# A change to a kernel

A Trainium2 kernel in Tile for eight cores. Each change is traced through the code before it is run; then its result is given, and at the end why.

## The inputs

From the reference program:

~~~python
D_MODEL = 1024
BATCH = 1
SEQ = 512
DEPTH = 1
D_MIX = D_MODEL
D_HG = D_MIX // 2
HG_HEAD_DIM = 128
HG_HEADS = D_HG // HG_HEAD_DIM
D_RG = D_MIX - D_HG
RG_BLOCKS = 8
RG_BLOCK_DIM = D_RG // RG_BLOCKS
RG_CONV_W = 4
RG_CONV_LEFT = RG_CONV_W // 2
RG_C = 8.0
D_FF = 2816
CHUNK = 64
EPS = 1e-6
N_MOD = 9
IN_COLS = 5 * D_HG + 2 * D_RG
kernel_name = "hymba_hgrn2_rglru_macaron_adaln"
~~~

The reference program's inputs, by name, type and shape, before any split over the cores:

~~~text
x: bfloat16 [1, 512, 1024]
c: bfloat16 [1, 1024]
w_ada: bfloat16 [1, 1024, 9216]
b_ada: bfloat16 [1, 9216]
ffn1_norm: bfloat16 [1, 1024]
ffn1_w1: bfloat16 [1, 1024, 2816]
ffn1_w3: bfloat16 [1, 1024, 2816]
ffn1_w2: bfloat16 [1, 2816, 1024]
mix_norm: bfloat16 [1, 1024]
w_in: bfloat16 [1, 1024, 3584]
hg_lb_fwd: bfloat16 [2, 512]
hg_lb_bwd: bfloat16 [2, 512]
hg_out_norm: bfloat16 [1, 128]
rg_conv_w: bfloat16 [1, 4, 512]
rg_conv_b: bfloat16 [1, 512]
rg_wa_fwd: bfloat16 [1, 8, 64, 64]
rg_ba_fwd: bfloat16 [1, 512]
rg_wx_fwd: bfloat16 [1, 8, 64, 64]
rg_bx_fwd: bfloat16 [1, 512]
rg_lam_fwd: bfloat16 [1, 512]
rg_wa_bwd: bfloat16 [1, 8, 64, 64]
rg_ba_bwd: bfloat16 [1, 512]
rg_wx_bwd: bfloat16 [1, 8, 64, 64]
rg_bx_bwd: bfloat16 [1, 512]
rg_lam_bwd: bfloat16 [1, 512]
w_out: bfloat16 [1, 1024, 1024]
ffn2_norm: bfloat16 [1, 1024]
ffn2_w1: bfloat16 [1, 1024, 2816]
ffn2_w3: bfloat16 [1, 1024, 2816]
ffn2_w2: bfloat16 [1, 2816, 1024]
final_norm: bfloat16 [1024]
~~~

## The kernel

This version passes the check below. Parts that the changes do not touch are left out, as marked.

~~~python
import numpy as np
import ml_dtypes
from concourse import mybir
import concourse.bass as bass
F32 = mybir.dt.float32
BF = mybir.dt.bfloat16
U8 = mybir.dt.uint8
AF = mybir.ActivationFunctionType
OP = mybir.AluOpType
ET = mybir.EngineType
G8 = [list(range(8))]
EPS = 1e-6
# ... lines 13 to 15 left out
LNEXP = "natural_log_exp_and_others"
EXPTH = "exp_and_others"
# ... lines 18 to 31 left out
def _tables():
    i = np.arange(128)
# ... lines 34 to 36 left out
    s64, t64 = (i % 64)[:, None], np.arange(64)[None, :]
    X64 = s64 ^ t64
    for d in (0, 1):
        le = (u <= t) if d == 0 else (u >= t)
        cols = []
        for lv in range(LV):
            m = 1 << lv
            bit = ((t & m) != 0) ^ bool(d)
            cols.append((X < m) & (le == bit))
        cols.append(le)
        cols.append(~le)
# ... lines 48 to 58 stand in the diff
            m = 1 << lv
            strict = (s64 < t64) if d == 0 else (s64 > t64)
            mk.append((X64 >= m) & (X64 < 2 * m) & strict)
        mk.append(np.broadcast_to((i < 64)[:, None] if d == 0 else (i >= 64)[:, None], (128, 64)))
        ms.append(np.concatenate([c.astype(np.uint8) for c in mk], 1))
    return np.stack(fl).astype(NPBF), np.stack(ms)
def _static():
    i = np.arange(128)
    ident = (i[:, None] == i[None, :]).astype(np.float32)
    dup = ((i[:, None] % 64) == (i[None, :] % 64)).astype(np.float32)
    return np.concatenate([ident, dup, np.ones((128, 128), np.float32)], 1).astype(NPBF)
def kernel(tc, ins, outs):
    with tc.manual_schedule(engines={ET.Activation, ET.PE, ET.DVE, ET.SP, ET.Pool}):
        _body(tc, ins, outs)
def _body(tc, ins, outs):
    nc = tc.nc
    V, S, P, T, Q = nc.vector, nc.scalar, nc.gpsimd, nc.tensor, nc.sync
    out = outs[0]
    tabs_np, mask_np = _tables()
    ntab = tabs_np.shape[2]
    tabs_d = nc.inline_tensor(tabs_np, name="tabs")
    mask_d = nc.inline_tensor(mask_np, name="msk")
    stat_d = nc.inline_tensor(_static(), name="stat")
# ... lines 82 to 92 stand in the diff
                T.matmul(d[:], lhsT=rhs[:, 0:128], rhs=rhs, start=True, stop=True)
        kp = lambda ap: ap.rearrange("(k p) c -> p k c", p=128)
        rows = lambda ap: ap.rearrange("(j p) -> j p", p=128)
        zer = sb.tile([128, 512], BF, name="zer")
        st1 = sb.tile([32, 128], BF, name="st1")
        st2 = sb.tile([64, 128], BF, name="st2")
        V.memset(st1[:], 0.0)
        V.memset(zer[:], 0.0)
        V.memset(st2[:], 0.0)
        stat = sb.tile([128, 384], BF, name="stat")
        ident, dup, ones = stat[:, 0:128], stat[:, 128:256], stat[:, 256:384]
        x_sb = sb.tile([128, 4, 1024], BF, name="x_sb")
        for j in range(4):
            Q.dma_start(out=x_sb[:, j, :], in_=ins["x"][0, j * 128:(j + 1) * 128, :])
        S.dma_start(out=stat[:], in_=stat_d[:, :])
        S.dma_start(out=st1[0:8, :], in_=rows(ins["c"][0]))
        S.dma_start(out=st1[8:16, :], in_=rows(ins["ffn1_norm"][0]))
        pid = Q.partition_id()
        head = pid // 2
        dr = pid % 2
        Q.dma_start(out=st1[16:18, :], in_=rows(ins["b_ada"][0, bass.ds(pid * 256, 256)]))
        wadaA = sb.tile([128, 8, 256], BF, name="wadaA")
        Q.dma_start(out=wadaA[:], in_=kp(ins["w_ada"][0])[:, :, bass.ds(pid * 256, 256)])
        xo = sb.tile([64, 1024], BF, name="xo")
        w1, w3, w2 = [None, None], [None, None], [None, None]
        def load_ffn(n, gate=None):
# ... lines 119 to 122 left out
            if gate is not None:
                for w in (w1[n], w3[n], w2[n]):
                    V.tensor_copy(w[0:1, 0, 0:1], gate)
            r1, r3 = kp(ins[f + "w1"][0]), kp(ins[f + "w3"][0])
            for k in (slice(0, 4), slice(4, 8)):
                if n == 0 and k.start:
                    yield
                Q.dma_start(out=w1[n][:, k, :], in_=r1[:, k, :])
                Q.dma_start(out=w3[n][:, k, :], in_=r3[:, k, :])
            Q.dma_start(out=w2[n][:, 0:2, :], in_=kp(ins[f + "w2"][0, 0:256]))
            Q.dma_start(out=w2[n][0:96, 2, :], in_=ins[f + "w2"][0, 256:352])
        loads1 = load_ffn(0)
        next(loads1)
        Q.dma_start(out=st2[0:7, :], in_=rows(ins["b_ada"][0, bass.ds(pid * 896 + 2048, 896)]))
        Q.dma_start(out=st2[33:35, :], in_=ins["hg_lb_fwd"][:, bass.ds(head * 128, 128)])
        Q.dma_start(out=st2[35:37, :], in_=ins["hg_lb_bwd"][:, bass.ds(head * 128, 128)])
        gates = [(P if j == 2 or i == 0 and j == 1 else Q, st2[37 + j:38 + j, 64 * i:64 * i + 64], ins["rg_%s_%s" % (nm, d)][0:1, :])
                 for i, d in enumerate(("fwd", "bwd")) for j, nm in enumerate(("ba", "bx", "lam"))]
        for eng, o, i in gates:
            if eng is Q:
                Q.dma_start(out=o, in_=i)
        pool_small = [(o, i) for eng, o, i in gates if eng is P]
        mhalf = sb.tile([128, 1], F32, name="mhalf")
        epst = sb.tile([128, 2], F32, name="epst")
        P.memset(mhalf[:], -0.5)
        P.memset(epst[:, 0:1], EPS)
        P.memset(epst[:, 1:2], 1e-18)
        P.dma_start(out=st2[8:16, :], in_=rows(ins["mix_norm"][0]))
        P.dma_start(out=st2[16:24, :], in_=rows(ins["ffn2_norm"][0]))
        P.dma_start(out=st2[24:32, :], in_=rows(ins["final_norm"]))
        P.dma_start(out=st2[32:33, :], in_=ins["hg_out_norm"][0:1, :])
        for a in (0, 64):
            P.dma_start(out=st2[40:44, a:a + 64], in_=ins["rg_conv_w"][0])
            P.dma_start(out=st2[44:45, a:a + 64], in_=ins["rg_conv_b"][0:1, :])
        def mods_mm(w, ntile, name):
            pm = psum("pm" + name)
            for j in range(ntile):
                for k in range(8):
                    T.matmul(pm[:, j:j + 1], lhsT=w[:, k, j * 128:(j + 1) * 128], rhs=cs[:, k:k + 1],
                             start=(k == 0), stop=(k == 7))
            return pm
        def mods_send(pm, ntile, bias, name):
            mine = sb.tile([128, ntile], F32, name="mm" + name)
            V.tensor_tensor(mine[:], pm[:, 0:ntile], bias, OP.add)
            ev = sb.tile([128, 8, ntile], F32, name="me" + name)
            with tc.collective(replica_groups=G8, shared_outs=[ev[:]], sems=1, stream="m" + name) as cc:
                inc = cc.remote_dma_broadcast_einops(ev[:], mine[:], remote_sem=cc.sems[0], repeat="R p f -> S p R f")
                cc.wait_inc(cc.sems[0], inc, acquire=[ev[:]])
# ... lines 171 to 175 left out
        def square(j):
            scr = wk.tile([128, 1024], BF, name="scr")
            xj = x_sb[:, j, :]
            if j != 1:
                S.activation(scr[:], xj, AF.Square, accum_out=ssq[:, j:j + 1])
            else:
                V.scalar_tensor_tensor(scr[:], xj, 1.0, xj, OP.mult, OP.mult, accum_out=ssq[:, j:j + 1])
        def rstd(j):
            V.tensor_scalar(mse[:, j:j + 1], ssq[:, j:j + 1], 1.0 / 1024, EPS, OP.mult, OP.add)
            P.tensor_tensor(rst[:, j:j + 1], mse[:, j:j + 1], mhalf[:, 0:1], OP.pow)
            if j != 1:
                o, i = pool_small.pop()
                P.dma_start(out=o, in_=i)
        def scale(j):
            xj = x_sb[:, j, :]
            V.tensor_scalar(xj, xj, rst[:, j:j + 1], None, OP.mult)
        def turn(j):
            pt = psum("pt%d" % j, BF, (128, 8, 128))
            for k in range(8):
                T.transpose(pt[:, k, :], x_sb[:, j, k * 128:(k + 1) * 128], ident)
# ... lines 196 to 198 left out
        S.preload_act_table_set(SILUSET)
        warm(8, zer[:])
# ... lines 201 to 203 left out
        p1 = psum("pst1", BF, (128, 32))
        T.transpose(p1[:], st1[:], ident[0:32, 0:32])
        rstd(1)
        scale(0)
# ... lines 208 to 214 left out
        scale(1)
        pt0 = turn(0)
        pt1 = turn(1)
        place(0, pt0, 0, 8, S.copy)
        scale(2)
        rstd(3)
        place(1, pt1, 0, 8, V.tensor_copy)
        scale(3)
        pt2 = turn(2)
        warm(1, zer[:])
        pm = mods_mm(wadaA, 2, "a")
        place(2, pt2, 0, 8, S.copy)
        mineA, evA = mods_send(pm, 2, v1[:, 16:18], "a")
        pt3 = turn(3)
        warm(2, zer[:])
        V.tensor_copy(w1[0][0:1, 4, 0:1], mineA[0:1, 0:1])
        V.tensor_copy(w3[0][0:1, 4, 0:1], mineA[0:1, 0:1])
        place(3, pt3, 0, 4, V.tensor_copy)
        place(3, pt3, 4, 8, S.copy)
        ga1 = sb.tile([128, 8], F32, name="ga1")
        V.scalar_tensor_tensor(ga1[:], evA[:, 8:16], 1.0, v1[:, 8:16], OP.add, OP.mult)
# ... lines 236 to 246 stand in the diff
        Q.dma_start(out=xo[:], in_=ins["x"][0, bass.ds(pid * 64, 64), :])
        wadaB = sb.tile([128, 8, 896], BF, name="wadaB", tag="wbig")
        Q.dma_start(out=wadaB[:], in_=kp(ins["w_ada"][0])[:, :, bass.ds(pid * 896 + 2048, 896)])
        win = sb.tile([128, 8, 512], BF, name="win")
# ... lines 251 to 258 stand in the diff
        msk = sb.tile([128, 8, 64], U8, name="msk")
        Q.dma_start(out=msk[:].rearrange("p l t -> p (l t)"), in_=mask_d.rearrange("d p c -> p d c")[:, bass.ds(dr, 1), :].rearrange("p d c -> p (d c)"))
        for tl, nm in ((wa, "wa"), (wx, "wx")):
            Q.dma_start(out=tl[0:64, 0:64], in_=ins["rg_%s_fwd" % nm][0, 0])
            Q.dma_start(out=tl[64:128, 64:128], in_=ins["rg_%s_bwd" % nm][0, 0])
        Q.dma_start(out=win[:, :, 256:384], in_=winr[:, :, bass.ds(head * 128 + 1536, 128)])
        Q.dma_start(out=wg[:], in_=winr[:, :, 2048:2560])
        h1 = sb.tile([128, 8, 512], BF, name="h1", tag="hev")
        for k in range(8):
            if k % 3 == 1:
                S.activation(h1[:, k, :], xT[:, k, :], AF.Identity, scale=ga1[:, k:k + 1], bias=evA[:, k:k + 1])
            else:
                V.tensor_scalar(h1[:, k, :], xT[:, k, :], ga1[:, k:k + 1], evA[:, k:k + 1], OP.mult, OP.add)
# ... lines 272 to 274 left out
        def ffn_up(n, rhs, ksplit, mid=None):
            hid = sb.tile([128, 3, 512], BF, name="hid%d" % n, tag="hid")
            acc = [(psum("pa"), psum("pb")) for _ in MT]
            def mm(mi, which, k):
                m0, mw = MT[mi]
                w = (w1, w3)[which][n]
                T.matmul(acc[mi][which][0:mw, :], lhsT=w[:, k, m0:m0 + mw], rhs=rhs(k), start=(k == 0), stop=(k == 7))
# ... lines 282 to 285 left out
            for mi, (m0, mw) in enumerate(MT):
# ... lines 287 to 293 left out
                if mi == 1 and mid is not None:
                    mid()
            return hid
        def ffn_down(n, hid, extra=None):
            rcv = [sb.tile([128, 8, b - a, 64], BF, name="yrcv%d%d" % (n, a), tag="yrcv%d" % a) for a, b in PC]
            snd = [sb.tile([128, b - a, 512], BF, name="ysnd%d%d" % (n, a), tag="ysnd%d" % a) for a, b in PC]
            with tc.collective(replica_groups=G8, shared_outs=[r[:] for r in rcv], sems=len(PC), stream="y") as cc:
                incs = []
                pys = {}
                def mm(dt, k):
                    if dt not in pys:
                        pys[dt] = psum("py")
                    mw = MT[k][1]
                    T.matmul(pys[dt][:], lhsT=w2[n][0:mw, k, dt * 128:(dt + 1) * 128], rhs=hid[0:mw, k, :],
# ... lines 308 to 311 left out
                for q, (a, b) in enumerate(PC):
                    for dt in range(a, b):
# ... lines 314 to 316 left out
                        if dt == 7:
                            V.tensor_copy(to[:, 0:256], py[:, 0:256])
                            S.copy(to[:, 256:512], py[:, 256:512])
                        elif dt in (2, 4, 6):
                            S.copy(to, py[:])
# ... lines 322 to 324 left out
                            extra(dt)
                    incs.append(cc.remote_dma_broadcast_einops(rcv[q][:], snd[q][:], remote_sem=cc.sems[q],
                                                               rearrange="R p d (S t) -> S p R d t"))
                for q in range(len(PC)):
                    cc.wait_inc(cc.sems[q], incs[q], acquire=[rcv[q][:]])
            return rcv
        def ffn_sums(rcv):
            for q, (a, b) in enumerate(PC):
                pr = psum("pr", F32, (128, (b - a) * 64))
# ... lines 334 to 340 stand in the diff
            pss = ps1.tile([128, 64], F32, name="po")
# ... lines 342 to 357 stand in the diff
            rs = sb.tile([128, 64], F32, name="rs" + name)
            S.activation(rs[:], ms[:], AF.Exp, scale=-0.5)
            return xnew, xg, rs
        def norm_gather(xg, rs, sh, name):
            ho = sb.tile([128, 8, 64], BF, name="ho" + name, tag="ho")
            ev = sb.tile([128, 8, 8, 64], BF, name="hev" + name, tag="hev")
            tmp = sb.tile([128, 8, 64], BF, name="htmp" + name, tag="htmp")
            with tc.collective(replica_groups=G8, shared_outs=[ev[:]], sems=len(AGP), stream="h") as cc:
                incs = []
                for i, (a, b) in enumerate(AGP):
                    n = b - a
                    V.tensor_tensor(tmp[:, a:b, :], xg[:, a:b, :], rs[:].unsqueeze(1).broadcast_to([128, n, 64]), OP.mult)
                    V.tensor_tensor(ho[:, a:b, :], tmp[:, a:b, :], sh[:, a:b].unsqueeze(2).broadcast_to([128, n, 64]), OP.add)
                    incs.append(cc.remote_dma_broadcast_einops(ev[:, a:b], ho[:, a:b, :], remote_sem=cc.sems[i],
                                                               repeat="R p d t -> S p d R t"))
                for i, (a, b) in enumerate(AGP):
                    cc.wait_inc(cc.sems[i], incs[i], acquire=[ev[:, a:b]])
            return ho, ev[:].rearrange("p d r t -> p d (r t)")
        v2 = sb.tile([128, 45], F32, name="v2")
        xcur = sb.tile([128, 8, 64], F32, name="x0T", tag="xres0")
        hb = sb.tile([128, 2], F32, name="hb")
        gnh = sb.tile([128, 1], F32, name="gnh")
        lbd = sb.tile([128, 2], F32, name="lbd")
        cdiag = sb.tile([128, 4, 128], BF, name="cdiag")
        tb = lambda i, n=1: tabs[:, i * 128:(i + n) * 128]
        def mid():
            p2 = psum("pst2", BF, (128, 64))
            T.transpose(p2[:], st2[:], ident[0:64, 0:64])
            V.tensor_copy(v2[:], p2[:, 0:45])
            pxo = psum("pxo", BF, (128, 512))
            for k in range(8):
                T.transpose(pxo[:, k * 64:(k + 1) * 64], xo[:, k * 128:(k + 1) * 128], ident[0:64, 0:64])
            V.tensor_copy(xcur[:].rearrange("p d t -> p (d t)"), pxo[:])
# ... lines 391 to 398 stand in the diff
        nlam = sb.tile([128, 1], F32, name="nlam")
        S.activation(nlam[:], v2[:, 39:40], AF.Softplus, scale=-1.0)
        S.preload_act_table_set(LNEXP)
        lbe_ = sb.tile([128, 2], F32, name="lbe_")
        S.activation(lbe_[:], lbd[:], AF.Exp)
        lbs = sb.tile([128, 2], F32, name="lbs")
        lb = sb.tile([128, 1], F32, name="lb")
        c2 = sb.tile([128, 2], F32, name="c2")
# ... lines 407 to 412 stand in the diff
                V.tensor_scalar(hsn[:, 1:2], nlam[:, 0:1], 4.0, None, OP.mult)
                V.tensor_scalar(lbe_[:], lbe_[:], 1.0, None, OP.add)
# ... lines 415 to 420 stand in the diff
                V.tensor_scalar(nc4[:], lb[:], 0.25, -0.25, OP.mult, OP.add)
            elif dt == 7:
                V.tensor_scalar(gm[:, 3, :], evB[:, 0:8], 0.5, None, OP.mult)
# ... lines 424 to 444 stand in the diff
        for _ in load_ffn(1, gate=hv[0:1, 7, 0:1]):
            pass
        def proj(c0, name):
            pp = psum(name)
            for k in range(8):
                T.matmul(pp[:], lhsT=win[:, k, c0:c0 + 128], rhs=hv[:, k, :], start=(k == 0), stop=(k == 7))
            return pp
        flat = lambda t: t[:].rearrange("p c v -> p (c v)")
        osnd = [sb.tile([128, 512], BF, name="osnd%d" % i) for i in range(2)]
        rc = [sb.tile([128, 8, 64], BF, name="orcv%d" % i) for i in range(2)]
        with tc.collective(replica_groups=G8, shared_outs=[r[:] for r in rc], sems=2, stream="o") as cc:
            incs = {}
            def send(i):
# ... lines 458 to 471 stand in the diff
                        ks = slice(c * 128 + h * 64, c * 128 + h * 64 + 64)
                        qs = slice(c * 128 + g * 64, c * 128 + g * 64 + 64)
                        T.matmul(pS[h * 64:(h + 1) * 64, c * 64:(c + 1) * 64], lhsT=get_k[:, ks], rhs=get_q[:, qs],
                                 start=True, stop=True)
                return pS
            mb = lambda i: msk[:, i, :].unsqueeze(1).broadcast_to([128, 4, 64])
# ... lines 478 to 493 stand in the diff
                if lv == 6:
# ... lines 495 to 668 stand in the diff
        def wo(dt, half):
# ... lines 670 to 693 stand in the diff
        hid2 = ffn_up(1, lambda k: hv3[:, k, :], 4)
        S.preload_act_table_set(LNEXP)
        rcv = ffn_down(1, hid2)
        xcur, xg, rs = residual(xcur, ffn_sums(rcv), gm[:, 2, :], v2[:, 24:32], "3")
        xfb = sb.tile([128, 8, 64], BF, name="xfb")
        fin = sb.tile([128, 512], BF, name="fin")
        fe = sb.tile([128, 8, 512], BF, name="fe", tag="fe")
        with tc.collective(replica_groups=G8, shared_outs=[fe[:]], sems=2, stream="f") as cc:
            incs = []
            for i in range(2):
                pf_ = psum("pfin", BF, (128, 256))
                for hf in range(2):
                    a = hf * 4 + i * 2
                    V.tensor_tensor(xfb[:, a:a + 2, :], xg[:, a:a + 2, :], rs[:].unsqueeze(1).broadcast_to([128, 2, 64]), OP.mult)
                    for d in range(2):
                        T.transpose(pf_[hf * 64:(hf + 1) * 64, d * 128:(d + 1) * 128], xfb[:, a + d, :], ident)
                V.tensor_copy(fin[:, i * 256:(i + 1) * 256], pf_[:])
                incs.append(cc.remote_dma_broadcast_einops(fe[:, :, i * 256:(i + 1) * 256], fin[:, i * 256:(i + 1) * 256],
                                                           remote_sem=cc.sems[i], repeat="R p f -> S p R f"))
            for i in range(2):
                cc.wait_inc(cc.sems[i], incs[i], acquire=[fe[:, :, i * 256:(i + 1) * 256]])
        ov = out[0].rearrange("(r t) (h f) -> h t r f", t=64, h=2)
        for i in range(2):
            cs_ = slice(i * 256, (i + 1) * 256)
            Q.dma_start(out=ov[0][:, :, cs_], in_=fe[0:64, :, cs_])
            S.dma_start(out=ov[1][:, :, cs_], in_=fe[64:128, :, cs_])
~~~

## The check

Each version is built for the chip and then run in the instruction-level simulator with its race detector on. The run must end, and the outputs must be finite and agree with the reference within bounds. A version can fail by a data race, a semaphore race, a deadlock, NaN or inf, wrong values, a read of memory that it has not written, or a refusal by the build. The simulator fills memory that was never written with NaN and refuses most reads of bytes that still belong to an earlier tile. Tile gives a tile its slot at its first write; tiles of one tag take their slots in the order in which the code first writes them, while other ready work may be reordered; a deadlock over slots is found when the kernel is built.

## Change 1, to the kernel above

~~~diff
--- before.py
+++ after.py
@@ -48,11 +48,9 @@
         e = np.arange(64)
         for a in (0, 1):
             pl = np.zeros((128, 128), np.float32)
-            pl[e + 64 * a, e + 64 * d] = 1
+            pl[e + 64 * a, e + 64 * d] = 0.5
             cols.append(pl)
-        pg = np.zeros((128, 128), np.float32)
-        pg[e, e + 64 * d] = 0.5
-        cols.append(pg)
+        cols.append((i // 64 == 1 - d)[:, None])
         fl.append(np.concatenate([c.astype(np.float32) for c in cols], 1))
         mk = [X64 == 0]
         for lv in range(LV - 1):
@@ -82,11 +80,17 @@
     with (
         tc.sbuf_pool(name="sb", bufs=1) as sb,
         tc.sbuf_pool(name="wk", bufs=2) as wk,
-        tc.psum_pool(name="ps", bufs=7) as ps,
+        tc.psum_pool(name="psp", bufs=3) as psp,
+        tc.psum_pool(name="pse", bufs=2) as pse,
+        tc.psum_pool(name="pss", bufs=2) as pss_,
         tc.psum_pool(name="ps1", bufs=1) as ps1,
     ):
-        def psum(name="p", dt=F32, shape=(128, 512)):
-            return ps.tile(list(shape), dt, name=name, tag="p")
+        ring = [0]
+        def psum(name="p", dt=F32, shape=(128, 512), pool=None):
+            if pool is None:
+                pool = (psp, pse, pss_, psp, pse, pss_, psp)[ring[0] % 7]
+                ring[0] += 1
+            return pool.tile(list(shape), dt, name=name, tag="p")
         def warm(n, rhs):
             d = ps1.tile([128, 512], F32, name="po")
             for _ in range(n):
@@ -236,11 +240,12 @@
         wa = sb.tile([128, 128], BF, name="wa")
         wx = sb.tile([128, 128], BF, name="wx")
         rxp = sb.tile([128, 516], BF, name="rxp")
-        V0 = sb.tile([128, 4, 128], BF, name="V0")
-        V1 = sb.tile([128, 4, 128], BF, name="V1")
+        VV = sb.tile([128, 4, 128], BF, name="VV")
+        f3 = sb.tile([128, 3, 512], BF, name="f3")
         Sin = sb.tile([128, 4, 128], BF, name="Sin")
-        for t in (wa, wx, rxp, V0, V1, Sin):
+        for t in (wa, wx, rxp, Sin):
             P.memset(t[:], 0.0)
+        P.memset(f3[:, 1, :], 1.0)
         vdr = V.partition_id() % 2
         for _ in loads1:
             pass
@@ -251,8 +256,8 @@
         wg = sb.tile([128, 8, 512], BF, name="wg")
         winr = kp(ins["w_in"][0])
         Q.dma_start(out=win[:, :, 128:256], in_=winr[:, :, bass.ds(dr * 512 + head * 128 + 512, 128)])
-        Q.dma_start(out=win[:, :, 384:448], in_=winr[:, :, bass.ds(pid * 64 + 3072, 64)])
-        Q.dma_start(out=win[:, :, 448:512], in_=winr[:, :, bass.ds(pid * 64 + 2560, 64)])
+        Q.dma_start(out=win[:, :, bass.ds(dr * 64 + 384, 64)], in_=winr[:, :, bass.ds(pid * 64 + 3072, 64)])
+        Q.dma_start(out=win[:, :, bass.ds(448 - dr * 64, 64)], in_=winr[:, :, bass.ds(pid * 64 + 2560, 64)])
         Q.dma_start(out=win[:, :, 0:128], in_=winr[:, :, bass.ds(head * 128, 128)])
         tabs = sb.tile([128, ntab], BF, name="tabs")
         Q.dma_start(out=tabs[:], in_=tabs_d.rearrange("d p c -> p d c")[:, bass.ds(dr, 1), :].rearrange("p d c -> p (d c)"))
@@ -334,7 +339,7 @@
                 for r in range(8):
                     T.matmul(pr[:], lhsT=ident, rhs=rcv[q][:, r].rearrange("p d t -> p (d t)"), start=(r == 0), stop=(r == 7))
                 yield a, b, pr
-        def residual(xold, sums, gate, ga, name):
+        def residual(xold, sums, gate, ga, name, lag=1):
             xnew = sb.tile([128, 8, 64], F32, name="x" + name, tag="xres" + name[-1])
             xg = sb.tile([128, 8, 64], F32, name="xg" + name, tag="xg")
             sq = wk.tile([128, 8, 64], BF, name="sq")
@@ -342,16 +347,17 @@
             def ss(a, b):
                 for d in range(a, b):
                     T.matmul(pss[:], lhsT=ones, rhs=sq[:, d, :], start=(d == 0), stop=(d == 7))
-            last = None
+            late = []
             for a, b, pr in sums:
-                if last:
-                    ss(*last)
-                last = (a, b)
+                if len(late) >= lag:
+                    ss(*late.pop(0))
+                late.append((a, b))
                 for d in range(a, b):
                     V.scalar_tensor_tensor(xnew[:, d, :], pr[:, (d - a) * 64:(d - a + 1) * 64], gate[:, d:d + 1],
                                            xold[:, d, :], OP.mult, OP.add)
                 S.activation(sq[:, a:b, :], xnew[:, a:b, :], AF.Square)
-            ss(*last)
+            for ab in late:
+                ss(*ab)
             V.tensor_tensor(xg[:], xnew[:], ga.unsqueeze(2).broadcast_to([128, 8, 64]), OP.mult)
             ms = wk.tile([128, 64], F32, name="ms")
             S.activation(ms[:], pss[:], AF.Ln, scale=1.0 / 1024, bias=epst[:, 0:1])
@@ -391,8 +397,6 @@
             V.tensor_scalar(hb[:], v2[:, 37:39], 0.5, None, OP.mult)
             V.tensor_scalar(gnh[:], v2[:, 32:33], 0.5, None, OP.mult)
             V.tensor_tensor(lbd[:], v2[:, 33:36:2], v2[:, 34:37:2], OP.subtract)
-            for j in range(4):
-                V.tensor_scalar(cdiag[64:128, j, :], dup[64:128, :], v2[64:128, 40 + j:41 + j], None, OP.mult)
         hid = ffn_up(0, lambda k: h1[:, k, :], 4, mid)
         pm = mods_mm(wadaB, 7, "b")
         _, evB = mods_send(pm, 7, v2[:, 0:7], "b")
@@ -407,6 +411,8 @@
         nc4 = sb.tile([128, 1], F32, name="nc4")
         hsn = sb.tile([128, 2], F32, name="hsn")
         gm = sb.tile([128, 4, 8], F32, name="gm")
+        rxm = sb.tile([128, 1], F32, name="rxm")
+        cwm = sb.tile([128, 4], F32, name="cwm")
         def extra(dt):
             if dt == 1:
                 V.tensor_scalar(hsn[:, 0:1], nlam[:, 0:1], -4.0, None, OP.mult)
@@ -415,6 +421,8 @@
             elif dt == 3:
                 V.reciprocal(lbs[:], lbe_[:])
                 V.tensor_copy(lb[:], lbs[:, bass.ds(vdr, 1)])
+                V.tensor_copy(rxm[:], tabs[:, 1408:1409])
+                V.tensor_scalar(cwm[:], v2[:, 40:44], rxm[:], None, OP.mult)
             elif dt == 5:
                 V.tensor_scalar(c2[:, 0:1], lb[:], -0.5, 0.5, OP.mult, OP.add)
                 V.tensor_scalar(c2[:, 1:2], lb[:], -0.25, 0.25, OP.mult, OP.add)
@@ -424,21 +432,14 @@
                 V.scalar_tensor_tensor(gm[:, 0, :], evB[:, 16:24], 1.0, v2[:, 8:16], OP.add, OP.mult)
                 V.scalar_tensor_tensor(gm[:, 1, :], evB[:, 40:48], 1.0, v2[:, 16:24], OP.add, OP.mult)
                 V.tensor_scalar(gm[:, 2, :], evB[:, 48:56], 0.5, None, OP.mult)
+            if dt in (4, 6):
+                for j in (dt - 4, dt - 3):
+                    V.tensor_scalar(cdiag[:, j, :], dup, cwm[:, j:j + 1], None, OP.mult)
         rcv = ffn_down(0, hid, extra)
         xcur, xg, rs = residual(xcur, ffn_sums(rcv), gm[:, 3, :], gm[:, 0, :], "1")
         S.preload_act_table_set(EXPTH)
-        warm(2, zer[:])
+        warm(6, zer[:])
         ho, hv = norm_gather(xg, rs, evB[:, 8:16], "2")
-        pgo = psum("pgo", F32, (128, 256))
-        for h in range(4):
-            for k in range(8):
-                T.matmul(pgo[:, h * 64:(h + 1) * 64], lhsT=wg[:, k, h * 128:(h + 1) * 128], rhs=ho[:, k, :],
-                         start=(k == 0), stop=(k == 7))
-        gth2 = sb.tile([128, 256], F32, name="gth2")
-        S.activation(gth2[:], pgo[:], AF.Tanh, scale=0.5)
-        sg = sb.tile([128, 4, 64], F32, name="sg")
-        V.scalar_tensor_tensor(sg[:].rearrange("p h t -> p (h t)"), gth2[:], 1.0, pgo[:], OP.add, OP.mult)
-        V.tensor_scalar(sg[:], sg[:], gnh[:], None, OP.mult)
         wout = sb.tile([128, 8, 1024], BF, name="wout", tag="wbig")
         V.tensor_copy(wout[0:1, 0, 0:1], hv[0:1, 7, 0:1])
         Q.dma_start(out=wout[:], in_=kp(ins["w_out"][0]))
@@ -458,14 +459,14 @@
                 incs[i] = cc.remote_dma_broadcast_einops(rc[i][:], osnd[i][:], remote_sem=cc.sems[i],
                                                          rearrange="R p (S t) -> S p R t")
             def expo(lv):
-                pe = psum("pe")
+                pe = psum("pe", pool=pse)
                 for c in range(4):
                     T.matmul(pe[:, c * 128:(c + 1) * 128], lhsT=lg[:, c, :], rhs=tb(lv), start=True, stop=True)
                 E = sb.tile([128, 512], BF, name="E%d" % lv)
                 S.activation(E[:], pe[:], AF.Exp)
                 return E
             def scores(get_k, get_q, cross):
-                pS = psum("pS", F32, (128, 256))
+                pS = psum("pS", F32, (128, 256), pool=pss_)
                 for c in range(4):
                     for h in range(2):
                         g = 1 - h if cross else h
@@ -478,16 +479,17 @@
             p3 = lambda p: p[:].rearrange("p (c t) -> p c t", t=64)
             qk = sb.tile([128, 3, 512], BF, name="qk")
             qT, kT = qk[:, 0, :], qk[:, 1, :]
-            qkf = qk[:].rearrange("p a t -> p (a t)")
             A = sb.tile([128, 2, 4, 64], BF, name="A")
             EE, MM, SS = {}, {}, {}
             def mk(lv):
                 m = 1 << lv
                 MM[lv] = sb.tile([128, 512], BF, name="M%d" % lv)
-                win2 = qkf[:, bass.ds((1 - vdr) * 512, 1024)]
+                win2 = lambda t: t[:].rearrange("p a t -> p (a t)")[:, bass.ds((1 - vdr) * 512, 1024)]
                 for h in range(2):
                     v = lambda t: t.rearrange("p (b h i) -> p b h i", h=2, i=m)[:, :, h, :]
-                    V.tensor_tensor(v(MM[lv][:]), v(EE[lv][:]), v(win2[:, h * 512:(h + 1) * 512]), OP.mult)
+                    half = slice(h * 512, (h + 1) * 512)
+                    e = EE[lv][:] if lv else win2(f3)[:, half]
+                    V.tensor_tensor(v(MM[lv][:]), v(e), v(win2(qk)[:, half]), OP.mult)
             def sc(lv):
                 SS[lv] = scores(MM[lv], MM[lv], lv == 6)
             def put(lv):
@@ -495,174 +497,190 @@
                     V.tensor_tensor(A[:, 1], p3(SS[lv]), mb(7), OP.mult)
                 else:
                     V.copy_predicated(A[:, 0], mb(lv + 1), p3(SS[lv]))
-            if True:
-                pf, prg, pq = psum("pf"), psum("prg"), psum("pq")
-                def pj(pp, c0, k):
-                    T.matmul(pp[:], lhsT=win[:, k, c0:c0 + 128], rhs=hv[:, k, :], start=(k == 0), stop=(k == 7))
-                for k in range(3):
-                    pj(pf, 128, k)
-                    pj(prg, 384, k)
-                    pj(pq, 0, k)
-                for k in range(3, 8):
-                    pj(pf, 128, k)
-                for k in range(3, 8):
-                    pj(prg, 384, k)
-                for k in range(3, 8):
-                    pj(pq, 0, k)
-                fth = sb.tile([128, 512], F32, name="fth")
-                S.activation(fth[:], pf[:], AF.Tanh, scale=0.5)
-                S.preload_act_table_set(LNEXP)
-                f1 = sb.tile([128, 512], F32, name="f1")
-                V.tensor_scalar(f1[:], fth[:], 1.0, 1e-18, OP.add, OP.max)
-                lgT = sb.tile([128, 512], BF, name="lgT")
-                S.activation(lgT[:], f1[:], AF.Ln, scale=c2[:, 0:1], bias=lb[:])
-                S.preload_act_table_set(EXPTH)
-                V.tensor_scalar(kT, fth[:], nc4[:], c2[:, 1:2], OP.mult, OP.add)
-                V.tensor_copy(rxp[:, 2:514], prg[:])
-                gx2 = sb.tile([64, 512], F32, name="gx2")
-                gx = rxp[0:64, 2:514]
-                P.tensor_tensor(gx2[:], gx, gx, OP.mult)
-                P.tensor_scalar(gx2[:], gx2[:], 0.044715, 1.0, OP.mult, OP.add)
-                P.tensor_tensor(gx2[:], gx2[:], gx, OP.mult)
-                qth = sb.tile([128, 512], BF, name="qth")
-                S.activation(qth[:], pq[:], AF.Tanh, scale=0.5)
-                plg = psum("plg", BF, (128, 512))
-                for j in range(4):
-                    T.transpose(plg[:, j * 128:(j + 1) * 128], lgT[:, j * 128:(j + 1) * 128], ident)
-                lg = sb.tile([128, 4, 128], BF, name="lg")
-                V.tensor_copy(flat(lg), plg[:])
-                pc = psum("pc")
-                for j in range(4):
-                    T.matmul(pc[:], lhsT=cdiag[64:128, j, :], rhs=rxp[64:128, j:j + 512], start=(j == 0), stop=(j == 3))
-                EE[6] = expo(6)
-                xc = sb.tile([128, 512], BF, name="xc")
-                V.tensor_scalar(xc[0:64, :], pc[0:64, :], v2[0:64, 44:45], None, OP.add)
-                S.activation(xc[64:128, ::-1], pc[64:128, :], AF.Identity, bias=v2[64:128, 44:45])
-                EE[5] = expo(5)
-                V.scalar_tensor_tensor(qk[:, 0, :], qth[:], 1.0, pq[:], OP.add, OP.mult)
-                V.tensor_copy(qk[:, 2, :], qk[:, 0, :])
-                EE[4] = expo(4)
-                pr_ = psum("pr_")
-                T.matmul(pr_[:], lhsT=wa[:], rhs=xc[:], start=True, stop=True)
-                pi_ = psum("pi_")
-                T.matmul(pi_[:], lhsT=wx[:], rhs=xc[:], start=True, stop=True)
-                mk(6)
-                tr = sb.tile([128, 512], F32, name="tr")
-                S.activation(tr[:], pr_[:], AF.Tanh, scale=0.5, bias=hb[:, 0:1])
-                th_ = sb.tile([128, 512], F32, name="th_")
-                S.activation(th_[:], tr[:], AF.Tanh, scale=hsn[:, 1:2], bias=hsn[:, 1:2])
-                aa = sb.tile([128, 512], F32, name="aa")
-                S.activation(aa[:], tr[:], AF.Exp, scale=hsn[:, 0:1], bias=hsn[:, 0:1])
-                a2 = sb.tile([128, 512], F32, name="a2")
-                S.activation(a2[:], aa[:], AF.Square)
-                mk(5)
-                S0 = scores(kT, qT, False)
-                V.tensor_tensor(A[:, 0], p3(S0), mb(0), OP.mult)
-                sc(6)
-                mk(4)
-                ti = sb.tile([128, 512], BF, name="ti")
-                S.activation(ti[:], pi_[:], AF.Tanh, scale=0.5, bias=hb[:, 1:2])
-                gth = sb.tile([64, 512], BF, name="gth")
-                S.activation(gth[:], gx2[:], AF.Tanh, scale=0.7978845608028654)
-                S.preload_act_table_set(LNEXP)
-                V.scalar_tensor_tensor(a2[:], a2[:], 1.0, th_[:], OP.add, OP.mult)
-                put(6)
-                EE[3] = expo(3)
-                pv = psum("pv")
-                for c in range(4):
-                    for k in range(8):
-                        T.matmul(pv[:, c * 128:(c + 1) * 128], lhsT=hv[:, k, c * 128:(c + 1) * 128], rhs=win[:, k, 256:384],
-                                 start=(k == 0), stop=(k == 7))
-                S.activation(a2[:], a2[:], AF.Ln, scale=0.25, bias=epst[:, 1:2])
-                sq_ = sb.tile([128, 512], BF, name="sq_")
-                S.activation(sq_[:], a2[:], AF.Exp, scale=0.5)
-                ix = sb.tile([128, 512], BF, name="ix")
-                V.scalar_tensor_tensor(ix[:], ti[:], 1.0, xc[:], OP.add, OP.mult)
-                sc(5)
-                put(5)
-                pR = psum("pR")
-                T.matmul(pR[:], lhsT=tb(8), rhs=flat(lg), start=True, stop=True)
-                eR = sb.tile([128, 512], BF, name="eR")
-                S.activation(eR[:], pR[:], AF.Exp)
-                pD = psum("pD", F32, (128, 4))
-                for c in range(4):
-                    T.matmul(pD[:, c:c + 1], lhsT=lg[:, c, :], rhs=ones[:, 0:1], start=True, stop=True)
-                D = sb.tile([128, 4], F32, name="D")
-                S.activation(D[:], pD[:], AF.Exp)
-                EE[2] = expo(2)
-                mk(3)
-                uu = sb.tile([128, 512], BF, name="uu")
-                V.tensor_tensor(uu[:], sq_[:], ix[:], OP.mult)
-                hh = sb.tile([128, 512], BF, name="hh")
-                V.tensor_tensor_scan(hh[:], aa[:], uu[:], 0.0, OP.mult, OP.add)
-                S.copy(V0[0:64].rearrange("p c v -> p (c v)"), pv[0:64, :])
-                S.copy(V1[64:128].rearrange("p c v -> p (c v)"), pv[64:128, :])
-                pk = psum("pk", BF, (128, 512))
-                for j in range(4):
-                    T.transpose(pk[:, j * 128:(j + 1) * 128], kT[:, j * 128:(j + 1) * 128], ident)
-                sc(4)
-                put(4)
-                kh = sb.tile([128, 4, 128], BF, name="kh")
-                V.tensor_tensor(flat(kh), eR[:], pk[:], OP.mult)
-                EE[1] = expo(1)
-                mk(2)
-                sc(3)
-                put(3)
-                EE[0] = expo(0)
-                gel = sb.tile([64, 512], BF, name="gel")
-                V.scalar_tensor_tensor(gel[:], gth[:], 1.0, gx, OP.add, OP.mult)
-                pU = psum("pU")
-                for c in range(4):
-                    T.matmul(pU[:, c * 128:(c + 1) * 128], lhsT=kh[:, c, :], rhs=V0[:, c, :], start=True, stop=False)
-                    T.matmul(pU[:, c * 128:(c + 1) * 128], lhsT=kh[:, c, :], rhs=V1[:, c, :], start=False, stop=True)
-                pU3 = pU[:].rearrange("p (c v) -> p c v", v=128)
-                phys = [vdr * (3 - 2 * i) + i for i in range(4)]
-                Sst = sb.tile([128, 3, 128], F32, name="Sst")
-                mk(1)
-                EC = expo(7)
-                sc(2)
-                put(2)
-                mk(0)
-                pgp = psum("pgp")
-                T.matmul(pgp[:], lhsT=tb(11)[0:64, :], rhs=gel[:], start=True, stop=True)
-                gp = sb.tile([128, 512], F32, name="gp")
-                S.copy(gp[:], pgp[:])
-                ph = psum("ph")
-                T.matmul(ph[:], lhsT=tb(9), rhs=hh[:], start=True, stop=False)
-                T.matmul(ph[:], lhsT=tb(10), rhs=hh[:, ::-1], start=False, stop=True)
-                V.tensor_copy(Sst[:, 0:1, :], pU3[:, bass.ds(phys[0], 1), :])
-                for i in range(1, 4):
-                    V.tensor_copy(Sin[:, bass.ds(phys[i], 1), :], Sst[:, i - 1:i, :])
-                    if i < 3:
-                        V.scalar_tensor_tensor(Sst[:, i, :], Sst[:, i - 1, :], D[:, bass.ds(phys[i], 1)],
-                                               pU3[:, bass.ds(phys[i], 1), :].rearrange("p c v -> p (c v)"), OP.mult, OP.add)
-                V.tensor_tensor(osnd[1][:], gp[:], ph[:], OP.mult)
-                send(1)
-                sc(1)
-                put(1)
-                Qh = sb.tile([128, 512], BF, name="Qh")
-                V.tensor_tensor(Qh[:], EC[:], qT, OP.mult)
-                sc(0)
-                put(0)
-                po = ps1.tile([128, 512], F32, name="po")
-                for c in range(4):
-                    c0 = c * 128
-                    T.matmul(po[:, c0:c0 + 128], lhsT=Sin[:, c, :], rhs=Qh[:, c0:c0 + 128], start=True, stop=False)
-                    T.matmul(po[:, c0:c0 + 64], lhsT=V0[:, c, :], rhs=A[:, 0, c, :], start=False, stop=False)
-                    T.matmul(po[:, c0:c0 + 64], lhsT=V1[:, c, :], rhs=A[:, 1, c, :], start=False, stop=False)
-                    T.matmul(po[:, c0 + 64:c0 + 128], lhsT=V1[:, c, :], rhs=A[:, 0, c, :], start=False, stop=False)
-                    T.matmul(po[:, c0 + 64:c0 + 128], lhsT=V0[:, c, :], rhs=A[:, 1, c, :], start=False, stop=True)
-                S.copy(osnd[0][:, 0:256], po[:, 0:256])
-                V.tensor_copy(osnd[0][:, 256:512], po[:, 256:512])
-                send(0)
-            for i in (1, 0):
-                cc.wait_inc(cc.sems[i], incs[i], acquire=[rc[i][:]])
-        r5 = [r[:].rearrange("p (h e) t -> p h e t", e=2) for r in rc]
-        om = sb.tile([128, 2, 4, 64], BF, name="om")
-        V.tensor_tensor(om[:, 1], r5[1][:, :, 0, :], r5[1][:, :, 1, :], OP.add)
-        V.tensor_tensor(om[:, 0], r5[0][:, :, 0, :], r5[0][:, :, 1, :], OP.add)
-        so = sb.tile([128, 4, 64], BF, name="so")
-        S.activation(so[:], om[:, 0], AF.Square)
+            pf, prg, pq = psum("pf", pool=psp), psum("prg", pool=psp), psum("pq", pool=psp)
+            def pj(pp, c0, k):
+                T.matmul(pp[:], lhsT=win[:, k, c0:c0 + 128], rhs=hv[:, k, :], start=(k == 0), stop=(k == 7))
+            for k in range(3):
+                pj(pf, 128, k)
+                pj(prg, 384, k)
+                pj(pq, 0, k)
+            for k in range(3, 8):
+                pj(pf, 128, k)
+            for k in range(3, 8):
+                pj(prg, 384, k)
+            for k in range(3, 8):
+                pj(pq, 0, k)
+            fth = sb.tile([128, 512], F32, name="fth")
+            S.activation(fth[:], pf[:], AF.Tanh, scale=0.5)
+            S.preload_act_table_set(LNEXP)
+            f1 = sb.tile([128, 512], F32, name="f1")
+            V.tensor_scalar(f1[:], fth[:], 1.0, 1e-18, OP.add, OP.max)
+            lgT = sb.tile([128, 512], BF, name="lgT")
+            S.activation(lgT[:], f1[:], AF.Ln, scale=c2[:, 0:1], bias=lb[:])
+            S.preload_act_table_set(EXPTH)
+            V.tensor_scalar(kT, fth[:], nc4[:], c2[:, 1:2], OP.mult, OP.add)
+            P.tensor_scalar(f3[:, 0, :], f1[:], c2[:, 0:1], lb[:], OP.mult, OP.add)
+            P.tensor_copy(f3[:, 2, :], f3[:, 0, :])
+            V.tensor_copy(rxp[:, 2:514], prg[:])
+            gx2 = sb.tile([128, 512], F32, name="gx2")
+            gx = rxp[:, 2:514]
+            P.tensor_tensor(gx2[:], gx, gx, OP.mult)
+            P.tensor_scalar(gx2[:], gx2[:], 0.044715, 1.0, OP.mult, OP.add)
+            P.tensor_tensor(gx2[:], gx2[:], gx, OP.mult)
+            qth = sb.tile([128, 512], BF, name="qth")
+            S.activation(qth[:], pq[:], AF.Tanh, scale=0.5)
+            plg = psum("plg", BF, (128, 512), pool=psp)
+            for j in range(4):
+                T.transpose(plg[:, j * 128:(j + 1) * 128], lgT[:, j * 128:(j + 1) * 128], ident)
+            lg = sb.tile([128, 4, 128], BF, name="lg")
+            V.tensor_copy(flat(lg), plg[:])
+            pc = psum("pc", pool=psp)
+            for j in range(4):
+                T.matmul(pc[:], lhsT=cdiag[:, j, :], rhs=rxp[:, j:j + 512], start=(j == 0), stop=(j == 3))
+            xc = sb.tile([128, 512], BF, name="xc")
+            V.scalar_tensor_tensor(qk[:, 0, :], qth[:], 1.0, pq[:], OP.add, OP.mult)
+            V.tensor_scalar(xc[0:64, :], pc[0:64, :], v2[0:64, 44:45], None, OP.add)
+            S.activation(xc[64:128, ::-1], pc[64:128, :], AF.Identity, bias=v2[64:128, 44:45])
+            EE[6] = expo(6)
+            EE[5] = expo(5)
+            V.tensor_copy(qk[:, 2, :], qk[:, 0, :])
+            mk(6)
+            pr_ = psum("pr_", pool=psp)
+            T.matmul(pr_[:], lhsT=wa[:], rhs=xc[:], start=True, stop=True)
+            pi_ = psum("pi_", pool=psp)
+            T.matmul(pi_[:], lhsT=wx[:], rhs=xc[:], start=True, stop=True)
+            S0 = scores(kT, qT, False)
+            mk(0)
+            EE[4] = expo(4)
+            mk(5)
+            V.tensor_tensor(A[:, 0], p3(S0), mb(0), OP.mult)
+            sc(6)
+            EE[3] = expo(3)
+            put(6)
+            sc(0)
+            put(0)
+            mk(4)
+            sc(5)
+            tr = sb.tile([128, 512], F32, name="tr")
+            S.activation(tr[:], pr_[:], AF.Tanh, scale=0.5, bias=hb[:, 0:1])
+            put(5)
+            mk(3)
+            ti = sb.tile([128, 512], BF, name="ti")
+            S.activation(ti[:], pi_[:], AF.Tanh, scale=0.5, bias=hb[:, 1:2])
+            EE[2] = expo(2)
+            sc(4)
+            put(4)
+            pv = psum("pv", pool=psp)
+            for c in range(4):
+                for k in range(8):
+                    T.matmul(pv[:, c * 128:(c + 1) * 128], lhsT=hv[:, k, c * 128:(c + 1) * 128], rhs=win[:, k, 256:384],
+                             start=(k == 0), stop=(k == 7))
+            EE[1] = expo(1)
+            sc(3)
+            put(3)
+            mk(2)
+            pR = psum("pR", pool=psp)
+            T.matmul(pR[:], lhsT=tb(8), rhs=flat(lg), start=True, stop=True)
+            eR = sb.tile([128, 512], BF, name="eR")
+            S.activation(eR[:], pR[:], AF.Exp)
+            pk = psum("pk", BF, (128, 512), pool=psp)
+            for j in range(4):
+                T.transpose(pk[:, j * 128:(j + 1) * 128], kT[:, j * 128:(j + 1) * 128], ident)
+            S.copy(flat(VV), pv[:])
+            mk(1)
+            kh = sb.tile([128, 4, 128], BF, name="kh")
+            V.tensor_tensor(flat(kh), eR[:], pk[:], OP.mult)
+            sc(2)
+            put(2)
+            pD = ps1.tile([128, 4], F32, name="po")
+            for c in range(4):
+                T.matmul(pD[:, c:c + 1], lhsT=lg[:, c, :], rhs=ones[:, 0:1], start=True, stop=True)
+            D = sb.tile([128, 4], F32, name="D")
+            S.activation(D[:], pD[:], AF.Exp)
+            EC = expo(7)
+            pU = psum("pU", pool=psp)
+            for c in range(4):
+                T.matmul(pU[:, c * 128:(c + 1) * 128], lhsT=kh[:, c, :], rhs=VV[:, c, :], start=True, stop=True)
+            pU3 = pU[:].rearrange("p (c v) -> p c v", v=128)
+            phys = [vdr * (3 - 2 * i) + i for i in range(4)]
+            Sst = sb.tile([128, 3, 128], F32, name="Sst")
+            sc(1)
+            put(1)
+            V.tensor_copy(Sst[:, 0:1, :], pU3[:, bass.ds(phys[0], 1), :])
+            for i in range(1, 4):
+                V.tensor_copy(Sin[:, bass.ds(phys[i], 1), :], Sst[:, i - 1:i, :])
+                if i < 3:
+                    V.scalar_tensor_tensor(Sst[:, i, :], Sst[:, i - 1, :], D[:, bass.ds(phys[i], 1)],
+                                           pU3[:, bass.ds(phys[i], 1), :].rearrange("p c v -> p (c v)"), OP.mult, OP.add)
+            Qh = sb.tile([128, 512], BF, name="Qh")
+            V.tensor_tensor(Qh[:], EC[:], qT, OP.mult)
+            th_ = sb.tile([128, 512], F32, name="th_")
+            S.activation(th_[:], tr[:], AF.Tanh, scale=hsn[:, 1:2], bias=hsn[:, 1:2])
+            aa = sb.tile([128, 512], F32, name="aa")
+            S.activation(aa[:], tr[:], AF.Exp, scale=hsn[:, 0:1], bias=hsn[:, 0:1])
+            a2 = sb.tile([128, 512], F32, name="a2")
+            P.tensor_tensor(a2[:], aa[:], aa[:], OP.mult)
+            gth = sb.tile([128, 512], F32, name="gth")
+            S.activation(gth[:], gx2[:], AF.Tanh, scale=0.7978845608028654)
+            pgo = psum("pgo", F32, (128, 256), pool=psp)
+            for h in range(4):
+                for k in range(8):
+                    T.matmul(pgo[:, h * 64:(h + 1) * 64], lhsT=wg[:, k, h * 128:(h + 1) * 128], rhs=ho[:, k, :],
+                             start=(k == 0), stop=(k == 7))
+            gth2 = sb.tile([128, 256], F32, name="gth2")
+            S.activation(gth2[:], pgo[:], AF.Tanh, scale=0.5)
+            S.preload_act_table_set(LNEXP)
+            po = ps1.tile([128, 512], F32, name="po")
+            for c in range(4):
+                c0 = c * 128
+                a0, a1 = slice(0, 64), slice(64, 128)
+                t0, t1 = slice(c0, c0 + 64), slice(c0 + 64, c0 + 128)
+                T.matmul(po[:, c0:c0 + 128], lhsT=Sin[:, c, :], rhs=Qh[:, c0:c0 + 128], start=True, stop=False)
+                T.matmul(po[:, t0], lhsT=VV[a0, c, :], rhs=A[a0, 0, c, :], start=False, stop=False)
+                T.matmul(po[:, t0], lhsT=VV[a1, c, :], rhs=A[a1, 1, c, :], start=False, stop=False)
+                T.matmul(po[:, t1], lhsT=VV[a1, c, :], rhs=A[a1, 0, c, :], start=False, stop=False)
+                T.matmul(po[:, t1], lhsT=VV[a0, c, :], rhs=A[a0, 1, c, :], start=False, stop=True)
+            V.tensor_copy(osnd[0][:], po[:])
+            send(0)
+            ix = sb.tile([128, 512], BF, name="ix")
+            P.tensor_scalar(ix[:], ti[:], 1.0, None, OP.add)
+            P.tensor_tensor(ix[:], ix[:], xc[:], OP.mult)
+            gel = sb.tile([128, 512], BF, name="gel")
+            P.tensor_scalar(gth[:], gth[:], 1.0, None, OP.add)
+            P.tensor_tensor(gel[:], gth[:], gx, OP.mult)
+            V.scalar_tensor_tensor(a2[:], a2[:], 1.0, th_[:], OP.add, OP.mult)
+            S.activation(a2[:], a2[:], AF.Ln, scale=0.25, bias=epst[:, 1:2])
+            sq_ = sb.tile([128, 512], BF, name="sq_")
+            S.activation(sq_[:], a2[:], AF.Exp, scale=0.5)
+            sg = sb.tile([128, 4, 64], F32, name="sg")
+            V.scalar_tensor_tensor(sg[:].rearrange("p h t -> p (h t)"), gth2[:], 1.0, pgo[:], OP.add, OP.mult)
+            V.tensor_scalar(sg[:], sg[:], gnh[:], None, OP.mult)
+            uu = sb.tile([128, 512], BF, name="uu")
+            V.tensor_tensor(uu[:], sq_[:], ix[:], OP.mult)
+            hh = sb.tile([128, 512], BF, name="hh")
+            V.tensor_tensor_scan(hh[:], aa[:], uu[:], 0.0, OP.mult, OP.add)
+            ph = psum("ph", pool=psp)
+            T.matmul(ph[:], lhsT=tb(9), rhs=hh[:], start=True, stop=False)
+            T.matmul(ph[:], lhsT=tb(10), rhs=hh[:, ::-1], start=False, stop=True)
+            r5 = [r[:].rearrange("p (h e) t -> p h e t", e=2) for r in rc]
+            om = sb.tile([128, 2, 4, 64], BF, name="om")
+            cc.wait_inc(cc.sems[0], incs[0], acquire=[rc[0][:]])
+            V.tensor_tensor(om[:, 0], r5[0][:, :, 0, :], r5[0][:, :, 1, :], OP.add)
+            so = sb.tile([128, 4, 64], BF, name="so")
+            S.activation(so[:], om[:, 0], AF.Square)
+            V.tensor_tensor(osnd[1][:], gel[:], ph[:], OP.mult)
+            send(1)
+            V.tensor_tensor(sg[:], sg[:], om[:, 0], OP.mult)
+            pso = psum("pso", F32, (128, 256), pool=psp)
+            T.matmul(pso[:], lhsT=ones, rhs=so[:].rearrange("p h t -> p (h t)"), start=True, stop=True)
+            mo = sb.tile([128, 256], F32, name="mo")
+            S.activation(mo[:], pso[:], AF.Ln, scale=1.0 / 128, bias=epst[:, 0:1])
+            ro = sb.tile([128, 256], F32, name="ro")
+            S.activation(ro[:], mo[:], AF.Exp, scale=-0.5)
+            og = sb.tile([128, 4, 64], BF, name="og")
+            V.tensor_tensor(og[:], sg[:], ro[:].rearrange("p (h t) -> p h t", t=64), OP.mult)
+            cc.wait_inc(cc.sems[1], incs[1], acquire=[rc[1][:]])
+            V.tensor_tensor(om[:, 1], r5[1][:, :, 0, :], r5[1][:, :, 1, :], OP.add)
         pyo = [psum("pyo", F32, (128, 128)) for _ in range(4)]
         for py in pyo:
             T.matmul(py[:], lhsT=zer[:, 0:128], rhs=zer[:, 0:128], start=True, stop=False)
@@ -670,24 +688,15 @@
             for k in range(half * 4, half * 4 + 4):
                 r_ = og[:, k, :] if k < 4 else om[:, 1, k - 4, :]
                 T.matmul(pyo[dt // 2][:, dt % 2 * 64:dt % 2 * 64 + 64], lhsT=wout[:, k, dt * 128:(dt + 1) * 128], rhs=r_,
-                         start=False, stop=(dt % 2 == 1 and half == 0 and k == 3))
+                         start=False, stop=(dt % 2 == 1 and half == 1 and k == 7))
         for dt in range(8):
-            wo(dt, 1)
-        pso = psum("pso", F32, (128, 256))
-        T.matmul(pso[:], lhsT=ones, rhs=so[:].rearrange("p h t -> p (h t)"), start=True, stop=True)
-        mo = sb.tile([128, 256], F32, name="mo")
-        S.activation(mo[:], pso[:], AF.Ln, scale=1.0 / 128, bias=epst[:, 0:1])
-        ro = sb.tile([128, 256], F32, name="ro")
-        S.activation(ro[:], mo[:], AF.Exp, scale=-0.5)
-        V.tensor_tensor(sg[:], sg[:], om[:, 0], OP.mult)
-        og = sb.tile([128, 4, 64], BF, name="og")
-        V.tensor_tensor(og[:], sg[:], ro[:].rearrange("p (h t) -> p h t", t=64), OP.mult)
+            wo(dt, 0)
         def mix_sums():
             for q in range(4):
-                wo(2 * q, 0)
-                wo(2 * q + 1, 0)
+                wo(2 * q, 1)
+                wo(2 * q + 1, 1)
                 yield 2 * q, 2 * q + 2, pyo[q]
-        xcur, xg, rs = residual(xcur, mix_sums(), evB[:, 24:32], gm[:, 1, :], "2")
+        xcur, xg, rs = residual(xcur, mix_sums(), evB[:, 24:32], gm[:, 1, :], "2", lag=4)
         S.preload_act_table_set(SILUSET)
         warm(6, zer[:])
         _, hv3 = norm_gather(xg, rs, evB[:, 32:40], "3")
~~~

### Trace

**1. Hunks.**
- `_tables`: the two `pl` blocks become 0.5. The `pg` block becomes one 0/1 column.
- Pools: PSUM `ps` (7) becomes `psp` 3, `pse` 2, `pss` 2; `ps1` stays 1. `psum` rotates over them.
- Tiles: `V0`, `V1` become `VV`; `f3` is new.
- `win` columns 384 to 512 are written at offsets that depend on `dr`.
- `residual` gets `lag`.
- `cdiag` moves from `mid` to `extra`, with new `rxm` and `cwm`.
- `pgo` and `sg` move into the collective; `warm(2` becomes `warm(6`.
- `mk(0)` reads `f3` instead of `EE[0]`.
- The main block is reordered, `po` uses half-partition operands, and send 0 precedes send 1.
- `wo` runs half 0 first, and `stop` moves to half 1.

**2. Table column.** Levels take blocks 0 to 6, `le` is 7, `~le` is 8 and the `pl` pair is 9 and 10. The new column is at 11*128 = 1408, which is what `tabs[:, 1408:1409]` reads. The width becomes 1409, and `ntab` follows the array. Consistent.

**3. Gate and conv halves.** With `dr` 0, columns 384:448 get the 3072 slice (gate, partitions 0 to 63) and 448:512 get the 2560 slice. The mask `i // 64 == 1` picks partitions 64 to 127. With `dr` 1 the offsets are 448 and 384, so the conv input is on 0 to 63 and the mask is `i // 64 == 0`. Neither range leaves `win`. `cdiag[:, j, :]` is `dup` times masked weights, so gate rows add zero.

The output sums 0.5 of both `hh` halves onto rows `e + 64*d`, where `gel` holds the gate. The other `ph` rows are zero and the other `gel` rows are finite. The old 0.5 from `pg` is kept exactly once.

**4. Who writes `cdiag` and `cwm`?** `cwm` comes at dt 3 from `rxm` and `v2[:, 40:44]`. At dt 4, j is 0 and 1; at dt 6, j is 2 and 3. All four slabs are written before `pc`, provided `extra` is called for each dt. Its guard is among the omitted lines; the printed call is `extra(dt)`. Two halves of conv weights are in `st2` through `for a in (0, 64)`, so rows 0 to 63 of `v2` hold them too.

**5. Level 0 without `expo(0)`.** At m = 1 only u == t survives `X < m`, where `le` is true. The exponent is `lg(t)` where `bit` is true and 0 elsewhere. For d = 0 that is odd t: h = 0 needs 1, h = 1 needs f. The window starts at 512 and gives `f3` slots 1 (ones) and 2 (f). For d = 1 it starts at 0 and gives f, then ones. `f3[:, 0, :]` is `f1*c2+lb`, the argument of the `Ln`. Pool writes slots 0 and 2, and slot 1 by memset; all operands are SBUF. This matches.

**6. Can the pools deadlock?** The plain ring uses `psp` at positions 0, 3, 6, `pse` at 1, 4 and `pss` at 2, 5, so seven consecutive tiles have seven slots. In the middle, `psp` runs `pf, prg, pq | plg, pc, pr_ | pi_, pv, pR | pk, pU, pgo | ph, pso`. `plg` needs `fth` to have read `pf`; `pc` needs the `rxp` copy; `pr_` needs `qth` and the `qk` write, both issued before it. `pv` needs both `xc` reads, `pR` needs `tr`, and `pk` needs `ti`, also earlier. `pU` needs the `VV` copy, `pgo` needs `eR`, `ph` needs `kh`, and `pso` needs the `Sst` reads.

For `pss`, S0 and sc(6) fill two slots. sc(0) waits for `A[:, 0]`, sc(5) for put(6), and sc(4) for put(0), each earlier on VectorE. For `pse`, `expo(4)` waits only for the activation of level 6. `pD` takes `po` in `ps1`, and the later `po` waits for `D`. No cycle appears.

**7. Collective order.** Each core issues send 0 before `cc.wait_inc(cc.sems[0], ...)`, and that wait depends on peers' send 0 only. Send 1 follows, and the wait on `sems[1]` follows send 1. The two use different semaphores.

**8. Tail accumulation and space.** `pyo` opens with a zero matmul per bank. Half 0 covers k 0 to 3 with `og`; half 1 covers k 4 to 7 with `om[:, 1]`, and the final k == 7 carries `stop`. With `lag=4`, four entries are stored and none popped in the loop; `ss` then runs d 0 to 7. SBUF changes by `f3` +3 KiB, `gth` +1, `VV` -1, `E0` -1 and `gp` -2: no real growth.

**9. ScalarE table sets.** `tr`, `ti`, the `E` exponentials, `th_`, `aa`, `gth` and `gth2` all come before `preload_act_table_set(LNEXP)`. The `Ln` of `a2` and `mo` and the `Exp` of `sq_` and `ro` come after it. Nothing is in the wrong set.

**10. The output matmuls.** Old code used full-height `V0` and `V1`, zero in the other half, so every matmul spanned 128 rows. Now there are
`T.matmul(po[:, t0], lhsT=VV[a0, c, :], rhs=A[a0, 0, c, :], ...)` and next
`T.matmul(po[:, t0], lhsT=VV[a1, c, :], rhs=A[a1, 1, c, :], ...)`.
Values: `VV[a0]` times `A[a0]` equals the old padded product, so arithmetic is intact. Operand starts are 0 and 64 with 64 rows each, which are legal tile positions.

Is the order between those two enough? Take c = 0: the first contracts partitions 0 to 63 and writes `po` columns 0 to 63 on 128 partitions. The second contracts 64 to 127 and writes the same columns of the same bank. Columns 64 to 127 then get `a1` followed by `a0`. c = 1 and c = 3 repeat this at 128 and 384, so all four chunks, 16 half-height matmuls, share the single 2 KiB bank of `po`.

The Trainium skill's page "PSUM — Partial Sum Buffer" says that different row tiles may not access one PSUM bank at the same time, that software must synchronise them, and that such a pair in one bank and quadrant raises a collision or gives silently wrong sums at tiny widths. Here the width is 64 fp32 columns. The page "TensorE: Matmul & The Clock Gate" says matmuls in different row groups run concurrently, about 4 ns apart, so program order does not separate them.

Does anything else order them? No semaphore, other engine or separate PSUM tile stands between the lines. TensorE-to-TensorE accesses inside one tile get queue order only, which does not suffice across row tiles. This suspicion stays open to the end.

**11. Other half-height uses.** The `p2` and `pxo` transposes use one row tile each. The `scores` matmuls are full height and differ in column tile, with disjoint partitions. Only `po` mixes row tiles.

**12. Weighing.** Tables, masks, pool slots, waits and accumulation close. What remains is the pair `VV[a0]`, `VV[a1]` accumulating into one bank of `po` with nothing ordering them, on every schedule. The forecast is a PSUM bank conflict between row tiles, reported as a race. The doubt is whether the detector models row tiles; if it does not, the values are right and the version would pass.

Verdict before the run: it fails with a data race (chance of passing: 42 in 100).

### Result

The version failed with a data race.

~~~text
concourse.bass_interp.WorkerRaceCondition: Worker process crashed during simulation: 1 (exit code 1), 2 (exit code 1), 3 (exit code 1), 4 (exit code 1), 5 (exit code 1), 6 (exit code 1), 7 (exit code 1), 8 (exit code 1)
Worker 1 raised bass_rust.PsumBankConflict: PSUM bank conflict (core 0): PE WRITE(po_1023) and the earlier PE WRITE(po_1023) both use PSUM bank 7, partitions 0-31, and nothing orders them: the earlier instruction is PE instruction #912 and engine PE is only synchronized with PE instructions through #844. PSUM collision: two Tensor Engine matmuls from different row tiles (stationary operands at SBUF partitions 0 and 64, tiling mode 64x128) write the same PSUM bank quadrant (partitions 0-127 and 0-127) without ordering. The PE array runs different row tiles of one tiling mode concurrently; on tr [cut]
Prior Instruction I-1025 :  PE Matmult out=[dt.float32@po_1023_set:[[512, 128], [1, 64]]] in=[dt.bfloat16@A_692_set:[[512, 64], [1, 64]], dt.bfloat16@VV_280_set:[[512, 64], [1, 128]]] start_tensor_calc=False stop_tensor_calc=False tile_size=(64, 128) tile_position=(0, 0) ldweights=False  layer=timed_kernel
Current Instruction I-1026 :  PE Matmult out=[dt.float32@po_1023_set:[[512, 128], [1, 64]]] in=[dt.bfloat16@A_692_set+33024:[[512, 64], [1, 64]], dt.bfloat16@VV_280_set+32768:[[512, 64], [1, 128]]] start_tensor_calc=False stop_tensor_calc=False tile_size=(64, 128) tile_position=(64, 0) ldweights=False  layer=timed_kernel
Prior Instruction Traceback:
File "kernel.py", line 70, in kernel
_body(tc, ins, outs)
File "kernel.py", line 639, in _body
T.matmul(po[:, t0], lhsT=VV[a0, c, :], rhs=A[a0, 0, c, :], start=False, stop=False)
~~~

## Trying a fix

Step 10 found this. I-1025 is its `VV[a0]` matmul and I-1026 its `VV[a1]` matmul, row tiles (0, 0) and (64, 0), both writing `po_1023` in bank 7. Here each row tile can have its own bank; `pse` can supply one, summed after evacuation.

~~~diff
--- before.py
+++ after.py
@@ -632,4 +632,5 @@
             S.preload_act_table_set(LNEXP)
             po = ps1.tile([128, 512], F32, name="po")
+            pox = psum("pox", pool=pse)
             for c in range(4):
                 c0 = c * 128
@@ -638,8 +639,9 @@
                 T.matmul(po[:, c0:c0 + 128], lhsT=Sin[:, c, :], rhs=Qh[:, c0:c0 + 128], start=True, stop=False)
                 T.matmul(po[:, t0], lhsT=VV[a0, c, :], rhs=A[a0, 0, c, :], start=False, stop=False)
-                T.matmul(po[:, t0], lhsT=VV[a1, c, :], rhs=A[a1, 1, c, :], start=False, stop=False)
-                T.matmul(po[:, t1], lhsT=VV[a1, c, :], rhs=A[a1, 0, c, :], start=False, stop=False)
+                T.matmul(pox[:, t0], lhsT=VV[a1, c, :], rhs=A[a1, 1, c, :], start=True, stop=True)
+                T.matmul(pox[:, t1], lhsT=VV[a1, c, :], rhs=A[a1, 0, c, :], start=True, stop=True)
                 T.matmul(po[:, t1], lhsT=VV[a0, c, :], rhs=A[a0, 1, c, :], start=False, stop=True)
-            V.tensor_copy(osnd[0][:], po[:])
+            S.copy(fth[:], pox[:])
+            V.tensor_tensor(osnd[0][:], fth[:], po[:], OP.add)
             send(0)
             ix = sb.tile([128, 512], BF, name="ix")
~~~

`po` keeps the full-height and lower-half matmuls, and `pox` takes only the upper half, once per column range. Its `pse` slot waits only for an earlier exponential. `fth` is dead by then, so SBUF does not grow, and the add reads one PSUM operand. The full-height and half-height matmuls still share `po`; the message did not object to the pair before I-1025. A fault behind the first, in the reordered collective or in the values, is the main doubt. Chance of passing: 77 in 100.

The patched version passed the check.

The run confirms that splitting the row tiles over `po` and `pox` clears the conflict and keeps the values within bounds; the patched version was not run on a chip. The patch cures the fault and keeps the half-height operands. It gives up accumulation in one bank, holds a `pse` slot for `pox`, adds a ScalarE copy before `send(0)`, and turns the VectorE copy there into an add.

## Why change 1 failed

The deciding rule is in the PSUM page and in the message: different row tiles of one tiling mode run concurrently, so queue order does not order their writes to one bank and quadrant.

Before the change, `V0` and `V1` were zero in the other half, so every one of these matmuls contracted all 128 partitions. All writes to `po` came from one full-height row tile, for which queue order suffices.

A run on the chip would go wrong too: the PSUM page records error 1004 for such writes at four or more fp32 columns per matmul, and these are 64 wide.

The trace in hindsight. The forecast was right. Step 10 decided it, naming the very pair in the message, and its count of half-height matmuls holds.

Step 4 rests on left-out lines: the guard around `extra(dt)` is not printed. The patched version keeps those `cdiag` writes and passes, which supports the step. The result settles the doubt in step 12 whether the detector models row tiles: it does. The table, pool and collective steps (2, 3, 5, 6, 7) concern lines that the patched version keeps, with one more tile in `pse`, so its pass agrees with their closing. No second fault showed.

To carry over. When full-height matmuls on zero-padded operands are replaced by half-partition slices, list the start partition of each stationary operand and the PSUM bank it writes. Within one tiling mode, stationary operands that start at different row-tile positions, such as partitions 0 and 64, are different row tiles, and TensorE queue order does not order their writes into one bank and quadrant.
